# A change to a kernel

A Trainium2 kernel in Tile. Each change is traced through the code before it is run; then its result is given, and at the end why.

## The inputs

From the reference program:

~~~python
D_MODEL = 4096
BATCH = 1
SEQ = 256
DEPTH = 1
DEC_BATCH = 1
DEC_SEQ = 64
PAST_LEN = 128
CHUNK = 64
Q_BLOCK = 128
PLE_DIM = 256
EPS = 1e-6
SB_HEADS = 16
SB_HEAD_DIM = 128
D_SB = SB_HEADS * SB_HEAD_DIM
SSD_HEADS = 32
SSD_HEAD_DIM = 64
D_SSD = SSD_HEADS * SSD_HEAD_DIM
SSD_GROUPS = 8
SSD_STATE = 128
SSD_HPG = SSD_HEADS // SSD_GROUPS
CONV_WIDTH = 4
CONV_CH = D_SSD + 2 * SSD_GROUPS * SSD_STATE
D_MIX = D_SB + D_SSD
N_IN = 4 * D_SB + CONV_CH + D_SSD + SSD_HEADS
_SPLITS = (D_SB, 2 * D_SB, 3 * D_SB, 4 * D_SB, 4 * D_SB + CONV_CH, 4 * D_SB + CONV_CH + D_SSD)
kernel_name = 'hymba_stickbreak_ssd_stream_step'
_drawn_inputs = setup_inputs
def setup_inputs(seed: int = 0) -> dict:
    key = jax.random.key(seed)
    ks = jax.random.split(key, 24)
    f32 = jnp.float32
    nrm = lambda k, shape, s=1.0: jax.random.normal(k, shape, f32) * s
    gain = lambda k, n: 1.0 + 0.01 * jax.random.normal(k, (DEPTH, n), f32)
    dt0 = jnp.exp(jax.random.uniform(ks[13], (DEPTH, SSD_HEADS), f32) * (jnp.log(0.1) - jnp.log(0.001)) + jnp.log(0.001))
    return {
        'x_prompt': nrm(ks[0], (BATCH, SEQ, D_MODEL)),
        'x_sample': nrm(ks[1], (DEC_BATCH, DEC_SEQ, D_MODEL)),
        'cache_k': nrm(ks[2], (DEPTH, DEC_BATCH, PAST_LEN, SB_HEADS, SB_HEAD_DIM)),
        'cache_v': nrm(ks[3], (DEPTH, DEC_BATCH, PAST_LEN, SB_HEADS, SB_HEAD_DIM)),
        'state_conv': nrm(ks[4], (DEPTH, DEC_BATCH, CONV_WIDTH - 1, CONV_CH)),
        'state_ssd': nrm(ks[5], (DEPTH, DEC_BATCH, SSD_HEADS, SSD_HEAD_DIM, SSD_STATE), 0.5),
        'p_prompt': nrm(ks[6], (DEPTH, BATCH, SEQ, PLE_DIM)),
        'p_sample': nrm(ks[7], (DEPTH, DEC_BATCH, DEC_SEQ, PLE_DIM)),
        'norm_pre': gain(ks[8], D_MODEL),
        'norm_post': gain(ks[9], D_MODEL),
        'w_in': nrm(ks[10], (DEPTH, D_MODEL, N_IN), D_MODEL ** -0.5),
        'conv_w': nrm(ks[11], (DEPTH, CONV_WIDTH, CONV_CH), CONV_WIDTH ** -0.5),
        'conv_b': nrm(ks[12], (DEPTH, CONV_CH), 0.01),
        'dt_bias': dt0 + jnp.log(-jnp.expm1(-dt0)),
        'a_log': jnp.log(jax.random.uniform(ks[14], (DEPTH, SSD_HEADS), f32, 1.0, 16.0)),
        'd_skip': gain(ks[15], SSD_HEADS),
        'sb_norm': gain(ks[16], D_SB),
        'ssd_norm': gain(ks[17], D_SSD),
        'w_out': nrm(ks[18], (DEPTH, D_MIX, D_MODEL), D_MIX ** -0.5),
        'w_ple_gate': nrm(ks[19], (DEPTH, D_MODEL, D_MODEL), D_MODEL ** -0.5),
        'w_ple_proj': nrm(ks[20], (DEPTH, PLE_DIM, D_MODEL), PLE_DIM ** -0.5),
        'ple_norm': gain(ks[21], D_MODEL),
    }
def setup_inputs(seed=0):
    import zlib
    import numpy as np
    out = dict(_drawn_inputs(seed))
    spreads = {}
    factors = {'norm_pre': 3.609,
     'norm_post': 119.056,
     'conv_b': 14.35,
     'd_skip': 200.0,
     'sb_norm': 200.0,
     'ssd_norm': 200.0,
     'ple_norm': 200.0,
     'state_ssd': 3.822}
    for name, (base, spread) in spreads.items():
        noise = np.random.default_rng([zlib.crc32(name.encode()), seed]).standard_normal(out[name].shape)
        drawn = base * np.exp(spread * noise) if base else spread * noise
        out[name] = __import__('jax').numpy.asarray(drawn.astype(out[name].dtype))
    for name, factor in factors.items():
        out[name] = (out[name] * factor).astype(out[name].dtype)
    return out
~~~

## The kernel

This version passes the check below.

~~~python
import math
from contextlib import ExitStack
import concourse.bass as bass
import concourse.tile as tile
from concourse import mybir
from concourse.masks import make_identity
from concourse._compat import with_exitstack
F32 = mybir.dt.float32
F32R = mybir.dt.float32r
AF = mybir.ActivationFunctionType
ALU = mybir.AluOpType
PSUM = bass.MemoryType.PSUM
DRAM = bass.MemoryType.DRAM
P = 128
D = 4096
TP = 256
TS = 64
T = TP + TS
NK = D // P
KG = 4
NG = NK // KG
NCOL = 256
SSDH = 32
EPS = 1e-6
OFF_K, OFF_V, OFF_G = 2048, 4096, 6144
OFF_X, OFF_B, OFF_C, OFF_Z, OFF_DT = 8192, 10240, 11264, 12288, 14336
PLE = 256
WIN = ((0, 128), (128, 256), (192, 320))
XE = 323
XS = 259
WINX = ((0, 128), (128, 256), (195, 323))
MASKED = -(2.0 ** 100)
CLAMP = -87.0
@with_exitstack
def hymba_step(
    ctx: ExitStack, tc: tile.TileContext,
    x_prompt, x_sample, cache_k, cache_v, state_conv, state_ssd, p_prompt, p_sample,
    norm_pre, norm_post, w_in, conv_w, conv_b, dt_bias, a_log, d_skip, sb_norm, ssd_norm,
    w_out, w_ple_gate, w_ple_proj, ple_norm,
    y_prompt, y_sample, k_prompt, v_prompt, conv_prompt, ssd_prompt,
    k_sample, v_sample, conv_sample, ssd_sample,
):
    nc = tc.nc
    V, S, G, PE, SY = nc.vector, nc.scalar, nc.gpsimd, nc.tensor, nc.sync
    const = ctx.enter_context(tc.tile_pool(name="const", bufs=1))
    statp = ctx.enter_context(tc.tile_pool(name="statp", bufs=4))
    actp = ctx.enter_context(tc.tile_pool(name="actp", bufs=NG))
    wp = ctx.enter_context(tc.tile_pool(name="wp", bufs=3))
    ps = ctx.enter_context(tc.tile_pool(name="ps", bufs=4, space=PSUM))
    dram = ctx.enter_context(tc.tile_pool(name="dram", bufs=1, space=DRAM))
    phase = ExitStack()
    const1 = phase.enter_context(tc.tile_pool(name="const1", bufs=1))
    pool = {"wk": phase.enter_context(tc.tile_pool(name="wk1", bufs=1)),
            "ug": phase.enter_context(tc.tile_pool(name="ug1", bufs=4)), "w": 13, "cols": 328}
    S.preload_act_table_set("natural_log_exp_and_others")
    def small(shape=None, dtype=F32):
        return pool["wk"].tile(list(shape or (P, pool["cols"])), dtype, tag="w", name="w", bufs=pool["w"])
    def big(dtype=F32):
        return pool["wk"].tile([P, 512], dtype, tag="b", name="b", bufs=7)
    def nat():
        return pool["wk"].tile([P, 3, P], F32, tag="nat", name="nat", bufs=6)
    def keep(cols=328):
        return pool["wk"].tile([P, cols], F32, tag="keep", name="keep", bufs=8)
    def aux():
        return ps.tile([P, 512], F32, tag="aux", name="aux", bufs=4)
    def group():
        return pool["ug"].tile([P, KG, T], F32, tag="ug", name="ug")
    def stat(shape=(P, T)):
        return statp.tile(list(shape), F32, tag="stat", name="stat")
    ident = const.tile([P, P], F32, name="ident")
    make_identity(nc, ident)
    ones = const.tile([P, P], F32, name="ones")
    V.memset(ones, 1.0)
    ones_r = const1.tile([P, P], F32R, name="ones_r")
    V.tensor_copy(ones_r, ones)
    eps = const.tile([P, 1], F32, name="eps")
    V.memset(eps, EPS)
    tiny = const.tile([P, 1], F32, name="tiny")
    V.memset(tiny, 2.0 ** -62)
    shift = const.tile([P, 1], F32, name="shift")
    V.memset(shift, -62.0 * math.log(2.0))
    gt = const1.tile([P, P], F32, name="gt")
    G.memset(gt, 1.0)
    G.affine_select(out=gt, in_=gt, compare_op=ALU.is_gt, fill=0.0, base=0, pattern=[[-1, P]], channel_multiplier=1)
    ident_r = const.tile([P, P], F32R, name="ident_r")
    V.tensor_copy(ident_r, ident)
    gt_r = const1.tile([P, P], F32R, name="gt_r")
    V.tensor_copy(gt_r, gt)
    fold = const1.tile([64, 32], F32, name="fold")
    V.tensor_add(fold, ident[0:64, 0:32], ident[0:64, 32:64])
    cap = const1.tile([P, 512], F32, name="cap")
    G.memset(cap, -MASKED)
    for c0, n, base in ((0, 128, 0), (320, 128, 0), (448, 64, 64)):
        G.affine_select(out=cap[:, c0:c0 + n], in_=cap[:, c0:c0 + n], compare_op=ALU.is_gt,
                        fill=MASKED, base=base, pattern=[[1, n]], channel_multiplier=-1)
    G.memset(cap[0:64, 448:512], MASKED)
    le = const1.tile([P, 448], F32, name="le")
    G.memset(le, 1.0)
    for c0, n, base in ((0, 128, 0), (256, 128, 0), (384, 64, 64)):
        G.affine_select(out=le[:, c0:c0 + n], in_=le[:, c0:c0 + n], compare_op=ALU.is_ge,
                        fill=0.0, base=base, pattern=[[1, n]], channel_multiplier=-1)
    G.memset(le[0:64, 384:448], 0.0)
    late = const1.tile([P, 1], F32, name="late")
    G.memset(late, 1.0)
    G.memset(late[0:64, :], 0.0)
    def columns(pool_, parts, name):
        rows = small((P, P))
        r = 0
        for ap in parts:
            n = ap.shape[0]
            SY.dma_start(rows[r:r + n, :], ap)
            r += n
        pt = aux()
        PE.transpose(pt[:, 0:r], rows[0:r, :], ident[0:r, 0:r])
        out = pool_.tile([P, r], F32, name=name)
        V.tensor_copy(out, pt[:, 0:r])
        return out
    def rowsof(ap):
        return ap.rearrange("(t p) -> t p", p=P)
    n_pre = columns(const, [rowsof(norm_pre[0])], "n_pre")
    def weights(src, kg, c0, nk=KG):
        raw = wp.tile([P, nk, NCOL], F32, tag="raw", name="raw", bufs=4)
        SY.dma_start(raw, src[kg * nk * P:(kg + 1) * nk * P, c0:c0 + NCOL].rearrange("(k p) c -> p k c", p=P))
        hi = wp.tile([P, nk, NCOL], F32R, tag="whi", name="whi")
        lo = wp.tile([P, nk, NCOL], F32R, tag="wlo", name="wlo")
        S.copy(hi, raw)
        V.tensor_sub(lo, raw, hi.bitcast(F32))
        return hi, lo
    def three(out, whi, wlo, xhi, xlo, start, stop):
        PE.matmul(out, whi, xhi, start=start, stop=False)
        PE.matmul(out, whi, xlo, start=False, stop=False)
        PE.matmul(out, wlo, xhi, start=False, stop=stop)
    pending = []
    def start(gen, delay=0):
        pending.append([gen, delay])
    def tick():
        for p in list(pending):
            if p[1] > 0:
                p[1] -= 1
                continue
            try:
                p[1] = (next(p[0]) or 1) - 1
            except StopIteration:
                pending.remove(p)
    def drain():
        while pending:
            tick()
    def project(specs, acts, nk=KG, order=range(NG), ticks=True):
        accs = [[ps.tile([P, 512], F32, tag=tag, name="acc", bufs=4)[:, 0:T] for _ in range(2)] for *_, tag in specs]
        ahead = weights(specs[0][0], order[0], specs[0][1], nk)
        for kg in order:
            xhi, xlo = acts(kg)
            for n, ((src, c0, _), acc) in enumerate(zip(specs, accs)):
                if n == 1 and kg != order[-1]:
                    acts(order[order.index(kg) + 1])
                whi, wlo = ahead or weights(src, kg, c0, nk)
                ahead = None
                for f in range(2):
                    for j in range(nk):
                        fs = slice(f * P, (f + 1) * P)
                        three(acc[f], whi[:, j, fs], wlo[:, j, fs], xhi[:, j, :], xlo[:, j, :],
                              kg == order[0] and j == 0, kg == order[-1] and j == nk - 1)
            if ticks:
                tick()
        return accs
    def act_group():
        return (actp.tile([P, KG, T], F32R, tag="ahi", name="ahi"),
                actp.tile([P, KG, T], F32R, tag="alo", name="alo"))
    def rsqrt_mean(out, total, n, shape):
        v, t = stat(shape), stat(shape)
        S.activation(out, total, AF.Ln, scale=1.0 / n, bias=eps)
        V.tensor_scalar(v, total, 1.0 / n, EPS, ALU.mult, ALU.add)
        S.activation(out, out, AF.Exp, scale=-0.5)
        V.tensor_mul(t, out, out)
        V.scalar_tensor_tensor(out=t, in0=t, scalar=-0.5, in1=v, op0=ALU.mult, op1=ALU.mult)
        V.scalar_tensor_tensor(out=out, in0=t, scalar=1.5, in1=out, op0=ALU.add, op1=ALU.mult)
    def factor_of(sqs, n):
        r = stat()
        pt = aux()
        for i, sq in enumerate(sqs):
            PE.matmul(pt[:, 0:T], ones, sq, start=i == 0, stop=i == len(sqs) - 1)
        rsqrt_mean(r, pt[:, 0:T], n, (P, T))
        return r
    def square(sq, t, soon):
        if soon:
            S.activation(sq, t, AF.Square)
        else:
            G.tensor_mul(sq, t, t)
    class Squares:
        def __init__(self, count):
            self.count, self.n, self.sum, self.apart = count, 0, stat(), []
        def add(self, make):
            soon = self.n >= self.count - 2
            if self.n == 0:
                make(self.sum, soon)
            else:
                sq = small()[:, 0:T]
                make(sq, soon)
                if self.n < self.count - 1:
                    G.tensor_add(self.sum, self.sum, sq)
                else:
                    self.apart.append(sq)
            self.n += 1
        def parts(self):
            return [self.sum] + self.apart
    xt_dram = dram.tile([P, NK, T], F32, name="xt_dram")
    u_dram = dram.tile([P, 16, T], F32, name="u_dram")
    ssq = const1.tile([P, 3, NG], F32, name="ssq")
    G.memset(ssq, 1.0)
    h_groups = []
    def load_h(g):
        if g < len(h_groups):
            return h_groups[g]
        cs = slice(g * KG * P, (g + 1) * KG * P)
        xs = []
        for w in range(3):
            n = 64 if w == 2 else P
            x = big()
            SY.dma_start(x[0:n, :], x_sample[0][:, cs] if w == 2 else x_prompt[0][w * P:(w + 1) * P, cs])
            xs.append(x)
        xr = group()
        ahi, alo = act_group()
        for j in range(KG):
            kt = g * KG + j
            js = slice(j * P, (j + 1) * P)
            pt = aux()
            PE.transpose(pt[:, 0:128], xs[0][:, js], ident)
            PE.transpose(pt[:, 128:256], xs[1][:, js], ident)
            PE.transpose(pt[:, 256:320], xs[2][0:TS, js], ident[0:TS, 0:TS])
            if j % 2:
                S.copy(xr[:, j, :], pt[:, 0:T])
            else:
                V.tensor_copy(xr[:, j, :], pt[:, 0:T])
            S.activation(ahi[:, j, :], xr[:, j, :], AF.Copy, scale=n_pre[:, kt:kt + 1])
            V.scalar_tensor_tensor(out=alo[:, j, :], in0=xr[:, j, :], scalar=n_pre[:, kt:kt + 1],
                                   in1=ahi[:, j, :].bitcast(F32), op0=ALU.mult, op1=ALU.subtract)
        SY.dma_start(xt_dram[:, g * KG:(g + 1) * KG, :], xr)
        for w in range(3):
            n = 64 if w == 2 else P
            S.activation(xs[w][0:n, :], xs[w][0:n, :], AF.Square, accum_out=ssq[0:n, w, g:g + 1])
        h_groups.append((ahi, alo))
        if g == NG - 1:
            token_factors()
        return h_groups[g]
    rx = const1.tile([P, T], F32, name="rx")
    def token_factors():
        rxn, tot = (const1.tile([P, 3], F32, name=n) for n in ("rxn", "tot"))
        V.reduce_sum(tot, ssq, axis=mybir.AxisListType.X)
        rsqrt_mean(rxn, tot, D, (P, 3))
        pt = aux()
        for w, (a, b) in enumerate(((0, 128), (128, 256), (256, 320))):
            n = b - a
            diag = small((P, P))
            V.tensor_scalar_mul(diag[0:n, 0:n], ident[0:n, 0:n], rxn[0:n, w:w + 1])
            PE.matmul(pt[:, a:b], ones[0:n, :], diag[0:n, 0:n], start=True, stop=True)
        V.tensor_copy(rx, pt[:, 0:T])
    qkv0 = project([(w_in[0], 0, "acc"), (w_in[0], OFF_K, "acc"), (w_in[0], OFF_V, "aux")], load_h)
    vec1 = columns(const, [rowsof(norm_post[0]), rowsof(ple_norm[0]), rowsof(conv_b[0])], "vec1")
    n_post, n_ple, cvb = (vec1[:, i * 32:(i + 1) * 32] for i in range(3))
    vec2 = columns(const1, [rowsof(sb_norm[0]), rowsof(ssd_norm[0])]
                   + [rowsof(state_conv[0, 0, j]) for j in range(3)], "vec2")
    n_sb, n_ssd = vec2[:, 0:16], vec2[:, 16:32]
    vec3 = columns(const1, [rowsof(conv_w[0, j]) for j in range(4)], "vec3")
    def gate_in(g):
        e = small()[:, 0:g.shape[-1]]
        V.tensor_scalar_max(e, g, CLAMP)
        return e
    def gate_out(es, vals, outs):
        rs = [small()[:, 0:e.shape[-1]] for e in es]
        for e in es:
            S.activation(e, e, AF.Exp, scale=-1.0)
        for e, r in zip(es, rs):
            S.activation(r, e, AF.Ln, scale=2.0 ** -62, bias=tiny)
        for r in rs:
            S.activation(r, r, AF.Exp, scale=-1.0, bias=shift)
        for e, r in zip(es, rs):
            V.scalar_tensor_tensor(out=e, in0=e, scalar=1.0, in1=r, op0=ALU.add, op1=ALU.mult)
        for e, r in zip(es, rs):
            V.scalar_tensor_tensor(out=r, in0=e, scalar=2.0, in1=r, op0=ALU.subtract, op1=ALU.mult)
        for r, val, out in zip(rs, vals, outs):
            V.scalar_tensor_tensor(out=out, in0=r, scalar=-1.0, in1=val, op0=ALU.mult, op1=ALU.mult)
    def silu(g):
        gate_out([gate_in(g)], [g], [g])
    u_groups = [None] * 8
    usq = [Squares(16), None]
    def put_u(i, ap_mul):
        if i % KG == 0:
            u_groups[i // KG] = group()
        if i == 16:
            usq[1] = Squares(16)
        u = u_groups[i // KG][:, i % KG, :]
        ap_mul(u)
        usq[i // 16].add(lambda sq, soon: square(sq, u, soon))
        if i >= 16 and i % KG == KG - 1:
            SY.dma_start(u_dram[:, i - 16 - KG + 1:i - 16 + 1, :], u_groups[i // KG])
    def to_rows(t, h, dst_p, dst_s, n):
        yield 1
        pt = aux()
        for w, (a, b) in enumerate(WIN):
            PE.transpose(pt[:, w * P:(w + 1) * P], t[:, a:b], ident)
        S.copy(n, pt[:, 0:3 * P].rearrange("p (w d) -> p w d", w=3))
        SY.dma_start(dst_p[0, 0].rearrange("(w p) h d -> p w h d", p=P)[:, :, h, :], n[:, 0:2, :])
        SY.dma_start(dst_s[0, 0, :, h, :], n[64:128, 2, :])
    def heads(ip):
        c0 = ip * NCOL
        hs = (ip * 2, ip * 2 + 1)
        qs, kts, vns, gss = [], [], [], []
        if ip == 0:
            q_accs, k_accs, v_accs = qkv0
        else:
            (q_accs,) = project([(w_in[0], c0, "acc")], load_h)
        for acc in q_accs:
            q = small()[:, 0:T]
            V.scalar_tensor_tensor(out=q, in0=acc, scalar=float(P) ** -0.5, in1=rx, op0=ALU.mult, op1=ALU.mult)
            qs.append(q)
        if ip:
            (k_accs,) = project([(w_in[0], OFF_K + c0, "acc")], load_h)
        for i, acc in enumerate(k_accs):
            t = small()[:, 0:T]
            V.tensor_mul(t, acc, rx)
            kts.append(t)
            start(to_rows(t, hs[i], k_prompt, k_sample, nat()), i)
        cks, cvs = [], []
        for h in hs:
            ck, cv = keep(P), keep(P)
            SY.dma_start(ck, cache_k[0, 0, :, h, :])
            SY.dma_start(cv, cache_v[0, 0, :, h, :])
            cks.append(ck)
            cvs.append(cv)
        if ip:
            (v_accs,) = project([(w_in[0], OFF_V + c0, "acc")], load_h)
        for i, acc in enumerate(v_accs):
            t = small()[:, 0:T]
            V.tensor_mul(t, acc, rx)
            vns.append(nat())
            start(to_rows(t, hs[i], v_prompt, v_sample, vns[i]), 2 * i)
            start(stick(hs[i], i, qs[i], kts[i], vns[i], cks[i], cvs[i], gss), 4 * i)
        if ip == 7:
            start(premix())
        for acc in project([(w_in[0], OFF_G + c0, "acc")], load_h)[0]:
            gr = small()[:, 0:T]
            V.tensor_mul(gr, acc, rx)
            silu(gr)
            gss.append(gr)
    def stick(h, i, q, k, vn, ck, cv, gss):
        pt = aux()
        PE.transpose(pt[:, 0:P], ck, ident)
        ckt = keep(P)
        S.copy(ckt, pt[:, 0:P])
        yield 1
        z = aux()
        PE.matmul(z[:, 0:256], k[:, 0:128], q[:, 0:256], start=True, stop=True)
        PE.matmul(z[:, 256:320], ckt, q[:, 256:320], start=True, stop=True)
        PE.matmul(z[:, 320:448], k[:, 128:256], q[:, 128:256], start=True, stop=True)
        PE.matmul(z[:, 448:512], k[:, 192:320], q[:, 256:320], start=True, stop=True)
        zm, l, sp = big(), big(), big()
        V.tensor_tensor(out=zm, in0=z, in1=cap, op=ALU.min)
        S.activation(l, zm, AF.Abs)
        S.activation(l, l, AF.Exp, scale=-1.0)
        S.activation(l, l, AF.Ln, bias=1.0)
        V.scalar_tensor_tensor(out=sp, in0=zm, scalar=0.0, in1=l, op0=ALU.max, op1=ALU.add)
        V.scalar_tensor_tensor(out=zm, in0=zm, scalar=0.0, in1=l, op0=ALU.min, op1=ALU.subtract)
        hi, lo = big(F32R), big(F32R)
        S.copy(hi, sp)
        V.tensor_sub(lo, sp, hi.bitcast(F32))
        yield 2
        later = aux()
        PE.matmul(later, gt_r, hi, start=True, stop=False)
        PE.matmul(later[:, 128:320], ones_r, hi[:, 320:512], start=False, stop=False)
        PE.matmul(later, gt_r, lo, start=False, stop=False)
        PE.matmul(later[:, 128:320], ones_r, lo[:, 320:512], start=False, stop=True)
        V.tensor_sub(zm, zm, later)
        S.activation(sp, zm, AF.Exp)
        yield 1
        while len(gss) <= i:
            yield 1
        o = aux()
        PE.matmul(o[:, 0:256], vn[:, 0, :], sp[:, 0:256], start=True, stop=False)
        PE.matmul(o[:, 128:256], vn[:, 1, :], sp[:, 320:448], start=False, stop=True)
        PE.matmul(o[:, 256:320], cv, sp[:, 256:320], start=True, stop=False)
        PE.matmul(o[:, 256:320], vn[:, 2, :], sp[:, 448:512], start=False, stop=True)
        put_u(h, lambda u: V.tensor_mul(u, o[:, 0:T], gss[i]))
    dt = const1.tile([P, 3, SSDH], F32, name="dt")
    dta = const1.tile([P, 3, SSDH], F32, name="dta")
    dend = const1.tile([P, 3, SSDH], F32, name="dend")
    dtah = const1.tile([P, 3, SSDH], F32R, name="dtah")
    dtal = const1.tile([P, 3, SSDH], F32R, name="dtal")
    bd = const1.tile([P, 16], F32, name="bd")
    dsk = const1.tile([P, 16], F32, name="dsk")
    ctail = const1.tile([P, 6, 32], F32, name="ctail")
    def steps():
        dtb = small((P, SSDH))
        SY.dma_start(dtb, dt_bias[0:1, :].broadcast_to([P, SSDH]))
        al = small((P, SSDH))
        SY.dma_start(al, a_log[0:1, :].broadcast_to([P, SSDH]))
        S.activation(al, al, AF.Exp)
        dpair = d_skip[0].rearrange("(u h) -> h u", h=2)
        for half in range(2):
            SY.dma_start(dsk[half * 64:(half + 1) * 64, :], dpair[half:half + 1, :].broadcast_to([64, 16]))
        dt_acc = aux()[:, 0:T]
        for kg in range(NG):
            part = small((P, KG, SSDH))
            SY.dma_start(part, w_in[0][kg * KG * P:(kg + 1) * KG * P,
                                       OFF_DT:OFF_DT + SSDH].rearrange("(k p) c -> p k c", p=P))
            hl = big(F32R).rearrange("p (k c) -> p k c", k=KG)
            G.memset(hl[:, :, 64:128].bitcast(F32), 0.0)
            S.copy(hl[:, :, 0:32], part)
            V.tensor_sub(hl[:, :, 32:64], part, hl[:, :, 0:32].bitcast(F32))
            yield 1
            for j in range(KG):
                for i, x in enumerate(load_h(kg)):
                    PE.matmul(dt_acc, hl[:, j, :], x[:, j, :], start=kg == j == i == 0,
                              stop=kg == NG - 1 and j == KG - 1 and i == 1)
        both = small()[0:64, 0:T]
        V.tensor_mul(both, dt_acc[0:64, :], rx[0:64, :])
        yield 1
        pt = aux()
        acc = pt[:, 0:3 * SSDH].rearrange("p (w h) -> p w h", w=3)
        for w, (a, b) in enumerate(WIN):
            PE.matmul(acc[:, w, :], both[:, a:b], fold, start=True, stop=True)
        r = small()[:, 0:96]
        r3 = r.rearrange("p (w h) -> p w h", w=3)
        V.tensor_add(r3, acc, dtb.unsqueeze(1).broadcast_to([P, 3, SSDH]))
        e, s, s2, p = (small()[:, 0:96] for _ in range(4))
        S.activation(e, r, AF.Abs)
        S.activation(e, e, AF.Exp, scale=-1.0)
        V.tensor_scalar_add(s, e, 2.0)
        V.reciprocal(s, s)
        V.tensor_mul(s, s, e)
        V.tensor_mul(s2, s, s)
        V.tensor_scalar(p, s2, 2.0 / 17, 2.0 / 15, ALU.mult, ALU.add)
        for d in (13, 11, 9, 7, 5, 3, 1):
            V.tensor_mul(p, p, s2)
            V.tensor_scalar_add(p, p, 2.0 / d)
        V.tensor_mul(p, p, s)
        dt2 = dt.rearrange("p w h -> p (w h)")
        V.scalar_tensor_tensor(out=dt2, in0=r, scalar=0.0, in1=p, op0=ALU.max, op1=ALU.add)
        V.tensor_scalar_mul(dt[:, 2, :], dt[:, 2, :], late)
        for w in range(3):
            V.scalar_tensor_tensor(out=dta[:, w, :], in0=dt[:, w, :], scalar=-1.0, in1=al,
                                   op0=ALU.mult, op1=ALU.mult)
        S.copy(dtah, dta)
        V.tensor_sub(dtal, dta, dtah.bitcast(F32))
        yield 3
        pt = aux()
        acc = pt[:, 0:3 * SSDH].rearrange("p (w h) -> p w h", w=3)
        PE.matmul(acc[:, 0, :], gt, dta[:, 0, :], start=True, stop=False)
        PE.matmul(acc[:, 0, :], ones, dta[:, 1, :], start=False, stop=True)
        PE.matmul(acc[:, 1:3, :], gt, dta[:, 1:3, :], start=True, stop=True)
        S.activation(dend, acc, AF.Exp)
        pt = aux()
        d2 = dta[:, 2, :].rearrange("p (u h) -> p u h", h=2)
        for half in range(2):
            PE.matmul(pt[half * 64:(half + 1) * 64, 0:16], ones[:, 0:64], d2[:, :, half], start=True, stop=True)
        S.activation(bd, pt[:, 0:16], AF.Exp)
    def conv(acc, ct, out):
        ext = small()
        G.memset(ext[:, 0:3], 0.0)
        G.tensor_copy(ext[:, 259:262], vec2[:, 32:128].rearrange("p (j t) -> p j t", t=32)[:, :, ct])
        V.tensor_mul(ext[:, 3:259], acc[:, 0:256], rx[:, 0:256])
        V.tensor_mul(ext[:, 262:326], acc[:, 256:320], rx[:, 256:320])
        G.tensor_copy(ctail[:, 0:3, ct], ext[:, 256:259])
        G.tensor_copy(ctail[:, 3:6, ct], ext[:, 323:326])
        c = small()[:, 0:XE]
        V.tensor_scalar(c, ext[:, 0:XE], vec3[:, ct:ct + 1], cvb[:, ct:ct + 1], ALU.mult, ALU.add)
        for j in range(1, 4):
            V.scalar_tensor_tensor(out=c, in0=ext[:, j:j + XE], scalar=vec3[:, j * 32 + ct:j * 32 + ct + 1],
                                   in1=c, op0=ALU.mult, op1=ALU.add)
        gate_out([gate_in(c)], [c], [out])
    def natural(src):
        pt = aux()
        for w, (a, b) in enumerate(WINX):
            PE.transpose(pt[:, w * P:(w + 1) * P], src[:, a:b], ident)
        return pt[:, 0:3 * P].rearrange("p (w d) -> p w d", w=3)
    def ssd_pair(gp):
        bcs = []
        for off, ct0 in ((OFF_B, 16), (OFF_C, 24)):
            for i, acc in enumerate(project([(w_in[0], off + gp * NCOL, "acc")], load_h)[0]):
                t = keep()
                conv(acc, ct0 + gp * 2 + i, t[:, 0:XE])
                bcs.append(t)
        made = [{}, {}]
        for i in range(2):
            start(group_prep(gp * 2 + i, bcs[i], bcs[2 + i], made[i]), 4 * i)
        for i in range(2):
            ssd_group(gp * 2 + i, made[i])
    def group_prep(g, bt, ct, made):
        h0 = small((P, 2, P))
        SY.dma_start(h0, state_ssd[0, 0].rearrange("(u a) p n -> (a p) u n", a=2)[:, g * 2:g * 2 + 2, :])
        yield 1
        bn = nat()
        S.copy(bn, natural(bt))
        yield 1
        pt = aux()
        for i in range(2):
            PE.transpose(pt[:, i * P:(i + 1) * P], h0[:, i, :], ident)
        h0t = small((P, 2, P))
        S.copy(h0t, pt[:, 0:256].rearrange("p (u n) -> p u n", u=2))
        yield 1
        pt = aux()
        PE.matmul(pt[:, 0:256], bt[:, 0:128], ct[:, 0:256], start=True, stop=True)
        PE.matmul(pt[:, 256:384], bt[:, 128:256], ct[:, 128:256], start=True, stop=True)
        PE.matmul(pt[:, 384:448], bt[:, 195:323], ct[:, XS:XE], start=True, stop=True)
        cb = big()
        V.tensor_mul(cb[:, 0:448], pt[:, 0:448], le)
        G.tensor_copy(cb[:, 448:512], ct[:, XS:XE])
        made.update(h0=h0, h0t=h0t, bn=bn, cb=cb)
    def ssd_group(g, made):
        ys, zs = {}, []
        for i, acc in enumerate(project([(w_in[0], OFF_X + g * NCOL, "acc")], load_h)[0]):
            t = keep()
            conv(acc, g * 2 + i, t[:, 0:XE])
            start(ssd_heads(g * 2 + i, i, t, made, ys), 2 + 2 * i)
        for i, acc in enumerate(project([(w_in[0], OFF_Z + g * NCOL, "acc")], load_h)[0]):
            z = small()[:, 0:T]
            V.tensor_mul(z, acc, rx)
            silu(z)
            zs.append(z)
        start(put_units(g, ys, zs))
    def put_units(g, ys, zs):
        for i in range(2):
            while i not in ys:
                yield 1
            put_u(16 + g * 2 + i, lambda u: V.tensor_mul(u, ys[i], zs[i]))
    def ssd_heads(u, i, xt, made, ys):
        while not made:
            yield 1
        cb, bn, h0, h0t = made["cb"], made["bn"], made["h0"][:, i, :], made["h0t"][:, i, :]
        xn = natural(xt)
        hs = slice(2 * u, 2 * u + 2)
        xdt, xde = nat(), nat()
        for w in range(3):
            def wide(t):
                return t[:, w, hs].unsqueeze(2).broadcast_to([P, 2, 64])
            def split(t):
                return t[:, w, :].rearrange("p (h d) -> p h d", h=2)
            V.tensor_mul(split(xdt), split(xn), wide(dt))
            V.tensor_mul(split(xde), split(xdt), wide(dend))
        wts = []
        for half in range(2):
            h = 2 * u + half
            gh, gl = big(F32R), big(F32R)
            for out, part in ((gh, dtah), (gl, dtal)):
                for c0, c1, w in ((0, 256, 0), (256, 384, 1), (384, 448, 2)):
                    V.tensor_scalar_mul(out[:, c0:c1], le[:, c0:c1], part[:, w, h:h + 1].bitcast(F32))
            yield 1
            if half == 0:
                st = aux()
                PE.matmul(st[:, 0:P], xde[:, 0, :], bn[:, 0, :], start=True, stop=False)
                PE.matmul(st[:, 0:P], xde[:, 1, :], bn[:, 1, :], start=False, stop=True)
                PE.matmul(st[:, P:2 * P], xde[:, 2, :], bn[:, 2, :], start=True, stop=True)
                so = small((P, 2, P))
                S.copy(so[:, 0, :], st[:, 0:P])
                V.scalar_tensor_tensor(out=so[:, 1, :], in0=h0, scalar=bd[:, u:u + 1], in1=st[:, P:2 * P],
                                       op0=ALU.mult, op1=ALU.add)
                for k, dst in enumerate((ssd_prompt, ssd_sample)):
                    SY.dma_start(dst[0, 0].rearrange("(u a) p n -> (a p) u n", a=2)[:, u, :], so[:, k, :])
            df = aux()
            PE.matmul(df[:, 0:448], gt_r, gh[:, 0:448], start=True, stop=False)
            PE.matmul(df[:, 0:448], gt_r, gl[:, 0:448], start=False, stop=False)
            PE.matmul(df[:, 128:256], ones_r, gh[:, 256:384], start=False, stop=False)
            PE.matmul(df[:, 128:256], ones_r, gl[:, 256:384], start=False, stop=True)
            PE.matmul(df[:, 448:512], ones_r, gh[:, 384:448], start=True, stop=False)
            PE.matmul(df[:, 448:512], ones_r, gl[:, 384:448], start=False, stop=True)
            wt = big()
            S.activation(wt, df, AF.Exp)
            V.tensor_mul(wt, wt, cb)
            wts.append(wt)
        yield 1
        y = aux()
        for half, wt in enumerate(wts):
            ph = slice(half * 64, half * 64 + 64)
            PE.matmul(y[ph, 0:256], xdt[:, 0, ph], wt[:, 0:256], start=True, stop=False)
            PE.matmul(y[ph, 128:256], xdt[:, 1, ph], wt[:, 256:384], start=False, stop=True)
            PE.matmul(y[ph, 256:320], xdt[:, 2, ph], wt[:, 384:448], start=True, stop=False)
            PE.matmul(y[ph, 256:320], h0t[:, ph], wt[:, 448:512], start=False, stop=True)
        out = small()[:, 0:T]
        for a, b, xo in ((0, 256, 0), (256, 320, XS)):
            V.scalar_tensor_tensor(out=out[:, a:b], in0=xt[:, xo:xo + b - a], scalar=dsk[:, u:u + 1],
                                   in1=y[:, a:b], op0=ALU.mult, op1=ALU.add)
        ys[i] = out
    factors = {}
    def ssd_factor():
        while usq[1].n < 16:
            yield 1
        yield 4
        factors["ssd"] = factor_of(usq[1].parts(), 2048)
    start(steps())
    heads(0)
    for gp in range(4):
        ssd_pair(gp)
    start(ssd_factor())
    def conv_tails():
        yield 1
        for i, dst in enumerate((conv_prompt, conv_sample)):
            pt = aux()
            PE.transpose(pt[0:96, 0:P], ctail[:, 3 * i:3 * i + 3, :].rearrange("p j t -> p (j t)"), ident)
            co = small()[0:96, 0:P]
            S.copy(co, pt[0:96, 0:P])
            SY.dma_start(dst[0, 0].rearrange("j (t p) -> (j t) p", p=P), co)
    start(conv_tails())
    mixed = (4, 5, 6, 7, 0, 1, 2, 3)
    m_parts = {}
    u_rows = {}
    def fetch_u(g):
        if 4 <= g < NG and g not in u_rows:
            u_rows[g] = [nat().rearrange("p w d -> p (w d)")[:, 0:T] for _ in range(KG)]
            for j, u in enumerate(u_rows[g]):
                SY.dma_start(u, u_dram[:, g * KG + j - 16, :])
    def load_mix(g):
        if g in m_parts:
            return m_parts[g]
        if g == 0:
            drain()
            factors["sb"] = factor_of(usq[0].parts(), 2048)
        fetch_u(g)
        ahi, alo = act_group()
        for j in range(KG):
            i = g * KG + j
            if i < 16:
                u, nw, r = u_groups[g][:, j, :], n_sb[:, i:i + 1], factors["sb"]
            else:
                u, nw, r = u_rows[g][j], n_ssd[:, i - 16:i - 15], factors["ssd"]
            V.scalar_tensor_tensor(out=u, in0=u, scalar=nw, in1=r, op0=ALU.mult, op1=ALU.mult)
            S.copy(ahi[:, j, :], u)
            V.tensor_sub(alo[:, j, :], u, ahi[:, j, :].bitcast(F32))
        m_parts[g] = (ahi, alo)
        fetch_u(g + 1)
        return m_parts[g]
    def premix():
        fetch_u(mixed[0])
        yield 4
        for g in mixed[:2]:
            load_mix(g)
            yield 2
    for ip in range(1, 8):
        heads(ip)
    m_joint = project([(w_out[0], 0, "acc"), (w_out[0], NCOL, "acc"), (w_out[0], 2 * NCOL, "aux")], load_mix, order=mixed)
    phase.close()
    pool["wk"] = ctx.enter_context(tc.tile_pool(name="wk2", bufs=1))
    pool["ug"] = ctx.enter_context(tc.tile_pool(name="ug2", bufs=NG))
    pool["w"], pool["cols"] = 10, T
    def two(dtype=F32, bufs=4):
        return pool["wk"].tile([P, 2, T], dtype, tag="two", name="two", bufs=bufs)
    phi, plo = (pool["wk"].tile([P, 2, T], F32R, tag="pl", name="pl", bufs=2) for _ in range(2))
    def load_p():
        pa = two()[:, :, 0:PLE]
        SY.dma_start(pa, p_prompt[0, 0].rearrange("(w p) c -> p w c", p=P))
        pb = two()[0:TS, 0, 0:PLE]
        SY.dma_start(pb, p_sample[0, 0])
        yield 6
        for j in range(2):
            js = slice(j * P, (j + 1) * P)
            pt = aux()
            PE.transpose(pt[:, 0:128], pa[:, 0, js], ident)
            PE.transpose(pt[:, 128:256], pa[:, 1, js], ident)
            PE.transpose(pt[:, 256:320], pb[:, js], ident[0:TS, 0:TS])
            S.copy(phi[:, j, :], pt[:, 0:T])
            V.tensor_sub(plo[:, j, :], pt[:, 0:T], phi[:, j, :].bitcast(F32))
    start(load_p())
    m_groups = []
    msq = Squares(NK)
    def put_m(f, acc):
        if f % KG == 0:
            m_groups.append(group())
        msq.add(lambda sq, _: S.activation(sq, acc, AF.Square))
        S.activation(m_groups[-1][:, f % KG, :], acc, AF.Copy, scale=n_post[:, f:f + 1])
    for fp in range(16):
        accs = m_joint[fp] if fp < 3 else project([(w_out[0], fp * NCOL, "acc")], load_mix, order=mixed)[0]
        for i, acc in enumerate(accs):
            put_m(fp * 2 + i, acc)
    embedded = []
    def embed():
        fp = len(embedded)
        (accs,) = project([(w_ple_proj[0], fp * NCOL, "aux")], lambda kg: (phi, plo), nk=2, order=(0,), ticks=False)
        e = pool["wk"].tile([P, 2, T], F32, tag="e", name="e", bufs=5)
        for i, acc in enumerate(accs):
            S.copy(e[:, i, :], acc)
        embedded.append([e[:, 0, :], e[:, 1, :]])
    embed()
    r_m = factor_of(msq.parts(), D)
    for _ in range(4):
        embed()
    x_parts = []
    def load_x2(g):
        if g < len(x_parts):
            return x_parts[g]
        ahi, alo = act_group()
        mg = m_groups[g]
        for j in range(KG):
            if j % 2 == 0:
                xt = two()
                SY.dma_start(xt, xt_dram[:, g * KG + j:g * KG + j + 2, :])
            m = mg[:, j, :]
            V.tensor_mul(m, m, r_m)
            (G if j % 2 else V).tensor_add(m, m, xt[:, j % 2, :])
            S.copy(ahi[:, j, :], m)
            V.tensor_sub(alo[:, j, :], m, ahi[:, j, :].bitcast(F32))
        x_parts.append((ahi, alo))
        return x_parts[g]
    pairs, g_rows = [], []
    gsq = Squares(NK)
    def put_pair(fp, gates, es):
        t = two()
        gate_out(gates, es, gates)
        for i, s in enumerate(gates):
            gsq.add(lambda sq, soon: square(sq, s, soon))
        for i, s in enumerate(gates):
            S.activation(t[:, i, :], s, AF.Copy, scale=n_ple[:, fp * 2 + i:fp * 2 + i + 1])
        pairs.append(t)
        start(to_token_rows(fp, t), 5)
    def to_token_rows(fp, t):
        if fp % 2 == 0:
            g_rows.append(group().rearrange("p k t -> p (k t)"))
        rows, half = g_rows[fp // 2], fp % 2
        pt = aux()
        for i in range(2):
            for w in range(2):
                PE.transpose(pt[:, w * NCOL + i * P:w * NCOL + (i + 1) * P], t[:, i, w * P:(w + 1) * P], ident)
        S.copy(rows[:, 0:1024].rearrange("p (w a c) -> p w a c", w=2, a=2)[:, :, half, :],
               pt.rearrange("p (w c) -> p w c", w=2))
        if half:
            pt = aux()
            for i in range(2):
                PE.transpose(pt[:, i * P:(i + 1) * P], t[:, i, TP - 64:T], ident)
                PE.transpose(pt[0:64, i * P:(i + 1) * P], pairs[fp - 1][:, i, TP:T], ident)
            S.copy(rows[:, 1024:1280], pt[:, 0:NCOL])
        yield 1
    joint = project([(w_ple_gate[0], 0, "acc"), (w_ple_gate[0], NCOL, "acc"), (w_ple_gate[0], 2 * NCOL, "aux")], load_x2)
    units = []
    for gp in range(NG // 2):
        for g in (2 * gp, 2 * gp + 1):
            units += [(0, [g]), (1, [g])]
        units.append((2, [2 * gp, 2 * gp + 1]))
    def residual(n, tag="aux"):
        w, groups = units[n]
        px = ps.tile([P, 512], F32, tag=tag, name="px", bufs=4)
        for k, g in enumerate(groups):
            if w < 2:
                for j in range(KG):
                    for i, t in enumerate(x_parts[g]):
                        PE.matmul(px[:, j * P:(j + 1) * P], t[:, j, w * P:(w + 1) * P], ident_r,
                                  start=i == 0, stop=i == 1)
                continue
            for j in range(2):
                cs = slice((2 * k + j) * P, (2 * k + j + 1) * P)
                for i, t in enumerate(x_parts[g]):
                    PE.matmul(px[:, cs], t[:, 2 + j, TP - 64:T], ident_r, start=i == 0, stop=i == 1)
                for i, t in enumerate(x_parts[g]):
                    PE.matmul(px[0:64, cs], t[:, j, TP:T].bitcast(F32), ident, is_transpose=True,
                              start=i == 0, stop=i == 1)
        return px
    pxs = []
    def some_residuals(count):
        for _ in range(count):
            y = pool["wk"].tile([P, 2, T], F32, tag="e", name="y", bufs=5).rearrange("p a t -> p (a t)")[:, 0:512]
            S.copy(y, residual(len(pxs)))
            pxs.append(y)
            yield 2
    def put_joint():
        for fp in range(3):
            put_pair(fp, joint[fp], embedded[fp])
            yield 1
            embed()
            yield 1
    joint = [[gate_in(acc) for acc in accs] for accs in joint]
    start(put_joint())
    for fp in range(3, 16):
        if fp == 15:
            start(some_residuals(4), 1)
        (accs,) = project([(w_ple_gate[0], fp * NCOL, "acc")], load_x2)
        put_pair(fp, [gate_in(acc) for acc in accs], embedded[fp])
        if fp + 5 < 16:
            embed()
    def finish(n, px):
        w, groups = units[n]
        for k, g in enumerate(groups):
            cols = 512 if w < 2 else NCOL
            y = g_rows[g][:, w * 512:w * 512 + cols]
            V.scalar_tensor_tensor(out=y, in0=y, scalar=r_g[:, w:w + 1], in1=px[:, k * cols:(k + 1) * cols],
                                   op0=ALU.mult, op1=ALU.add)
            if w == 1:
                SY.dma_start(y_prompt[0][:, g * 512:(g + 1) * 512].rearrange("(w p) c -> p w c", p=P),
                             g_rows[g][:, 0:1024].rearrange("p (w c) -> p w c", w=2))
            elif w == 2:
                SY.dma_start(y_sample[0][:, g * 512:(g + 1) * 512].rearrange("t (a c) -> a t c", a=2), y)
    banks = 0
    for _ in range(4):
        banks += 1
        pxs.append(residual(len(pxs), ("acc", "aux")[banks % 2]))
    r_g = const.tile([P, 3], F32, name="r_g")
    total, last = gsq.parts()
    pt = aux()
    for w, (a, b) in enumerate(((0, 128), (128, 256), (256, 320))):
        for half in range(2 if w == 2 else 1):
            rows = pt[half * 64:half * 64 + b - a, w:w + 1]
            PE.matmul(rows, total[:, a:b], ones[:, 0:1], start=True, stop=False)
            PE.matmul(rows, last[:, a:b], ones[:, 0:1], start=False, stop=True)
    rsqrt_mean(r_g, pt[:, 0:3], D, (P, 3))
    drain()
    for n in range(len(units)):
        finish(n, pxs[n])
        if len(pxs) < len(units):
            banks += 1
            pxs.append(residual(len(pxs), ("acc", "aux")[banks % 2]))
_INS = ['x_prompt', 'x_sample', 'cache_k', 'cache_v', 'state_conv', 'state_ssd', 'p_prompt', 'p_sample',
        'norm_pre', 'norm_post', 'w_in', 'conv_w', 'conv_b', 'dt_bias', 'a_log', 'd_skip', 'sb_norm', 'ssd_norm',
        'w_out', 'w_ple_gate', 'w_ple_proj', 'ple_norm']
_OUTS = [((1, 256, 4096), 'float32'), ((1, 64, 4096), 'float32'),
         ((1, 1, 256, 16, 128), 'float32'), ((1, 1, 256, 16, 128), 'float32'),
         ((1, 1, 3, 4096), 'float32'), ((1, 1, 32, 64, 128), 'float32'),
         ((1, 1, 64, 16, 128), 'float32'), ((1, 1, 64, 16, 128), 'float32'),
         ((1, 1, 3, 4096), 'float32'), ((1, 1, 32, 64, 128), 'float32')]
def kernel(**inputs):
    import numpy as _np
    import concourse.bacc as _bacc
    import concourse.tile as _tile
    from concourse import mybir as _mybir
    from concourse.bass_utils import run_bass_kernel_spmd as _run
    nc = _bacc.Bacc("TRN2", target_bir_lowering=False, num_devices=1)
    arrays, args = {}, []
    for name in _INS:
        a = _np.ascontiguousarray(inputs[name])
        arrays[f"in_{name}_dram"] = a
        args.append(nc.dram_tensor(f"in_{name}_dram", a.shape, _mybir.dt.from_np(a.dtype), kind="ExternalInput").ap())
    for i, (shape, dtype) in enumerate(_OUTS):
        dt = _mybir.dt.from_np(_np.dtype(dtype))
        args.append(nc.dram_tensor(f"out_{i}_dram", shape, dt, kind="ExternalOutput").ap())
    with _tile.TileContext(nc) as tc:
        hymba_step(tc, *args)
    r = _run(nc, [arrays], core_ids=[0])
    return tuple(r.results[0][f"out_{i}_dram"] for i in range(len(_OUTS)))
~~~

## The check

Each version is built for the chip and then run in the instruction-level simulator with its race detector on. The run must end, and the outputs must be finite and agree with the reference within bounds. A version can fail by a data race, a semaphore race, a deadlock, NaN or inf, wrong values, a read of memory that it has not written, or a refusal by the build. The simulator fills memory that was never written with NaN and refuses most reads of bytes that still belong to an earlier tile. Tile gives a tile its slot at its first write; tiles of one tag take their slots in the order in which the code first writes them, while other ready work may be reordered; a deadlock over slots is found when the kernel is built. The race detector takes semaphore waits and drains, with what follows from them, as order. Queue order serves between TensorE's matmuls and transposes, except in the row-tile case below; on another engine it does not order a compute instruction's write after an earlier compute instruction's read, whatever the distance. It also counts as data races, when nothing orders them, two engines on one PSUM bank and 32-partition quadrant, reads included; two matmuls from different row tiles of one tiling mode into one bank and quadrant; and two Pool instructions in which different Q7 cores both read or both write the same 16 partitions, the cores being counted from each operand's start partition. A wait on an engine's compute instruction covers its earlier compute instructions. Most reads of SBUF or PSUM bytes last written under another tensor's name are refused, padding included.

## Change 1, to the kernel above

~~~diff
--- before.py
+++ after.py
@@ -383,8 +383,8 @@
     dt = const1.tile([P, 3, SSDH], F32, name="dt")
     dta = const1.tile([P, 3, SSDH], F32, name="dta")
     dend = const1.tile([P, 3, SSDH], F32, name="dend")
-    dtah = const1.tile([P, 3, SSDH], F32R, name="dtah")
-    dtal = const1.tile([P, 3, SSDH], F32R, name="dtal")
+    off = const1.tile([P, SSDH, 8], F32, name="off")
+    sums_dram = dram.tile([SSDH, 512], F32, name="sums_dram")
     bd = const1.tile([P, 16], F32, name="bd")
     dsk = const1.tile([P, 16], F32, name="dsk")
     ctail = const1.tile([P, 6, 32], F32, name="ctail")
@@ -439,9 +439,35 @@
         for w in range(3):
             V.scalar_tensor_tensor(out=dta[:, w, :], in0=dt[:, w, :], scalar=-1.0, in1=al,
                                    op0=ALU.mult, op1=ALU.mult)
-        S.copy(dtah, dta)
-        V.tensor_sub(dtal, dta, dtah.bitcast(F32))
+        tri, rest, after, first = (small((P, P)) for _ in range(4))
+        G.memset(tri, 1.0)
+        G.affine_select(out=tri, in_=tri, compare_op=ALU.is_ge, fill=0.0, base=0, pattern=[[1, P]],
+                        channel_multiplier=-1)
+        G.memset(tri[0:64, 64:128], 0.0)
+        V.tensor_scalar_mul(after, gt, -1.0)
+        V.tensor_copy(rest, after)
+        V.memset(rest[64:128, 0:64], 0.0)
+        V.tensor_copy(rest[:, 64:128], tri[:, 64:128])
+        V.memset(first, 0.0)
+        V.memset(first[0:64, :], -1.0)
         yield 3
+        pt = aux()
+        PE.matmul(pt[0:32, 0:128], dta[:, 0, :], tri, start=True, stop=True)
+        PE.matmul(pt[0:32, 128:256], dta[:, 1, :], tri, start=True, stop=True)
+        PE.matmul(pt[0:32, 256:320], dta[:, 2, :], tri[:, 64:128], start=True, stop=True)
+        sums = big()
+        S.copy(sums[0:32, 0:256], pt[0:32, 0:256])
+        V.tensor_copy(sums[0:32, 256:448], pt[0:32, 128:320])
+        V.tensor_copy(sums[0:32, 448:512], pt[0:32, 256:320])
+        SY.dma_start(sums_dram, sums[0:32, :])
+        pt = aux()
+        acc = pt[:, 0:7 * SSDH].rearrange("p (k h) -> p k h", k=7)
+        for k, mat, w in ((0, tri, 0), (1, rest, 0), (4, tri, 1), (5, rest, 1), (6, tri, 2), (2, after, 0)):
+            PE.matmul(acc[:, k, :], mat, dta[:, w, :], start=True, stop=True)
+        PE.matmul(acc[:, 3, :], after, dta[:, 0, :], start=True, stop=False)
+        PE.matmul(acc[:, 3, :], first, dta[:, 1, :], start=False, stop=True)
+        V.tensor_copy(off[:, :, 0:7], acc.rearrange("p k h -> p h k"))
+        G.memset(off[:, :, 7:8], 0.0)
         pt = aux()
         acc = pt[:, 0:3 * SSDH].rearrange("p (w h) -> p w h", w=3)
         PE.matmul(acc[:, 0, :], gt, dta[:, 0, :], start=True, stop=False)
@@ -536,44 +562,37 @@
                 return t[:, w, :].rearrange("p (h d) -> p h d", h=2)
             V.tensor_mul(split(xdt), split(xn), wide(dt))
             V.tensor_mul(split(xde), split(xdt), wide(dend))
-        wts = []
+        sums = []
         for half in range(2):
-            h = 2 * u + half
-            gh, gl = big(F32R), big(F32R)
-            for out, part in ((gh, dtah), (gl, dtal)):
-                for c0, c1, w in ((0, 256, 0), (256, 384, 1), (384, 448, 2)):
-                    V.tensor_scalar_mul(out[:, c0:c1], le[:, c0:c1], part[:, w, h:h + 1].bitcast(F32))
-            yield 1
-            if half == 0:
-                st = aux()
-                PE.matmul(st[:, 0:P], xde[:, 0, :], bn[:, 0, :], start=True, stop=False)
-                PE.matmul(st[:, 0:P], xde[:, 1, :], bn[:, 1, :], start=False, stop=True)
-                PE.matmul(st[:, P:2 * P], xde[:, 2, :], bn[:, 2, :], start=True, stop=True)
-                so = small((P, 2, P))
-                S.copy(so[:, 0, :], st[:, 0:P])
-                V.scalar_tensor_tensor(out=so[:, 1, :], in0=h0, scalar=bd[:, u:u + 1], in1=st[:, P:2 * P],
-                                       op0=ALU.mult, op1=ALU.add)
-                for k, dst in enumerate((ssd_prompt, ssd_sample)):
-                    SY.dma_start(dst[0, 0].rearrange("(u a) p n -> (a p) u n", a=2)[:, u, :], so[:, k, :])
-            df = aux()
-            PE.matmul(df[:, 0:448], gt_r, gh[:, 0:448], start=True, stop=False)
-            PE.matmul(df[:, 0:448], gt_r, gl[:, 0:448], start=False, stop=False)
-            PE.matmul(df[:, 128:256], ones_r, gh[:, 256:384], start=False, stop=False)
-            PE.matmul(df[:, 128:256], ones_r, gl[:, 256:384], start=False, stop=True)
-            PE.matmul(df[:, 448:512], ones_r, gh[:, 384:448], start=True, stop=False)
-            PE.matmul(df[:, 448:512], ones_r, gl[:, 384:448], start=False, stop=True)
-            wt = big()
-            S.activation(wt, df, AF.Exp)
-            V.tensor_mul(wt, wt, cb)
-            wts.append(wt)
+            t = big()
+            SY.dma_start(t, sums_dram[2 * u + half:2 * u + half + 1, :].broadcast_to([P, 512]))
+            sums.append(t)
+        yield 1
+        st = aux()
+        PE.matmul(st[:, 0:P], xde[:, 0, :], bn[:, 0, :], start=True, stop=False)
+        PE.matmul(st[:, 0:P], xde[:, 1, :], bn[:, 1, :], start=False, stop=True)
+        PE.matmul(st[:, P:2 * P], xde[:, 2, :], bn[:, 2, :], start=True, stop=True)
+        so = small((P, 2, P))
+        S.copy(so[:, 0, :], st[:, 0:P])
+        V.scalar_tensor_tensor(out=so[:, 1, :], in0=h0, scalar=bd[:, u:u + 1], in1=st[:, P:2 * P],
+                               op0=ALU.mult, op1=ALU.add)
+        for k, dst in enumerate((ssd_prompt, ssd_sample)):
+            SY.dma_start(dst[0, 0].rearrange("(u a) p n -> (a p) u n", a=2)[:, u, :], so[:, k, :])
+        for half, t in enumerate(sums):
+            t8 = t.rearrange("p (k c) -> p k c", k=8)
+            V.tensor_sub(t8, t8, off[:, 2 * u + half, :].unsqueeze(2).broadcast_to([P, 8, 64]))
+            V.tensor_scalar_min(t, t, 0.0)
+            S.activation(t, t, AF.Exp)
+            V.tensor_mul(t, t, cb)
         yield 1
         y = aux()
-        for half, wt in enumerate(wts):
-            ph = slice(half * 64, half * 64 + 64)
-            PE.matmul(y[ph, 0:256], xdt[:, 0, ph], wt[:, 0:256], start=True, stop=False)
-            PE.matmul(y[ph, 128:256], xdt[:, 1, ph], wt[:, 256:384], start=False, stop=True)
-            PE.matmul(y[ph, 256:320], xdt[:, 2, ph], wt[:, 384:448], start=True, stop=False)
-            PE.matmul(y[ph, 256:320], h0t[:, ph], wt[:, 448:512], start=False, stop=True)
+        pieces = ((0, 256, 0, 0, True, False), (128, 256, 256, 1, False, True),
+                  (256, 320, 384, 2, True, False), (256, 320, 448, 3, False, True))
+        for a, b, c, w, first_, last_ in pieces:
+            for half, wt in enumerate(sums):
+                ph = slice(half * 64, half * 64 + 64)
+                PE.matmul(y[ph, a:b], h0t[:, ph] if w == 3 else xdt[:, w, ph], wt[:, c:c + b - a],
+                          start=first_, stop=last_)
         out = small()[:, 0:T]
         for a, b, xo in ((0, 256, 0), (256, 320, XS)):
             V.scalar_tensor_tensor(out=out[:, a:b], in0=xt[:, xo:xo + b - a], scalar=dsk[:, u:u + 1],
~~~

### Trace

1. The diff, hunk by hunk.
 - Hunk 1: `dtah`, `dtal` leave `const1`; `off` [P,32,8] enters `const1`, and `sums_dram` [32,512] enters the DRAM pool.
 - Hunk 2, in `steps`: four `w` tiles (`tri`, `rest`, `after`, `first`) live across `yield 3`; two new `aux` banks, one `b` tile `sums`, a DMA to `sums_dram`, and writes to `off`.
 - Hunk 3, in `ssd_heads`: `gh`, `gl`, `df`, `wt` go. Two `b` tiles are loaded by broadcast DMA, then subtracted, clamped, exponentiated and multiplied by `cb`. One yield fewer. The `y` matmuls alternate halves.

2. Matrices. `tri` keeps 1 where i − p ≥ 0, and `G.memset(tri[0:64, 64:128], 0.0)` makes it an inclusive cumulative sum inside each 64-row chunk. `after` is −gt, which is −1 for p > s. `rest` is `after` with rows 64:128 of columns 0:64 zeroed, and `tri` in columns 64:128. `first` is −1 on rows 0:64. Every cell is written before PE reads it. The Pool operations all start at partition 0, so the Q7 core counts agree.

3. Columns of `sums`. `pt[0:32, 0:320]` gets three matmuls, all with start and M=32. A later start clears bits only, and none of these accumulates. Columns 0:256 come from pt 0:256, columns 256:448 from pt 128:320, and columns 448:512 from pt 256:320. All 512 columns of rows 0:32 are written, so the DMA of `sums[0:32, :]` reads nothing unwritten.

4. Does sums − off equal the old `df`? The old value is the sum of dta over s < p ≤ t.
 - k=0 (t 0..63): off is the chunk's cumulative sum at s, giving cum(t) − cum(s).
 - k=1 (t 64..127): for s < 64, off is −Σ over s<p<64; for s ≥ 64 it is the second chunk's cumulative sum at s. Both are right.
 - k=2: off is −Σ p>s of dta0. Correct for the first chunk of window 1.
 - k=3: the same, plus `first` on `dta[:, 1, :]`, which is minus the whole first chunk of window 1. Correct.
 - k=4 and 5 repeat 0 and 1 with w=1. For k=6, `dta[:, 2, :]` is zero on rows below 64 through `late`, and column t means row 64+t, matching `tri[:, 64:128]`.
 - k=7: off is 0, so the full cumulative sum decays the state, as `ones_r` on `gh[:, 384:448]` did.
 All eight agree.

5. Masked cells: can a positive difference overflow? For k=0 and s ≥ 64 the difference mixes chunks and can be positive. `V.tensor_scalar_min(t, t, 0.0)` bounds it before Exp, and `cb` is zero there through `le`. True unmasked differences are never positive, so the clamp does not bend them. No inf.

6. Precision. The old form summed only the terms between s and t; the new one subtracts two chunk sums. The operands are F32 (`dta`, `tri`), not split. dt_bias is the inverse softplus of 0.001 to 0.1, so most dt are small; chunk sums of hundreds to a few thousand leave roughly 1e-5 to 1e-4 in the exponent for the fastest heads. The check's bound is not printed. Chunks of 64 keep the sums short. This is a small open risk.

7. `acc` with seven slots. Each `acc[:, k, :]` uses start; only k=3 accumulates, and its two matmuls are last and adjacent. Per the Trainium skill's PSUM page, another start in the same bank × quadrant between them would clear the bits; in code order none does. Their operands are written three ticks earlier. Columns reach 224 of 512.
 `V.tensor_copy(off[:, :, 0:7], acc.rearrange("p k h -> p h k"))` reads PSUM on VectorE, which is legal. Pool's memset fills slice 7 in SBUF. Every slice of `off` has its writer.

8. Engines on one bank: `S.copy(sums[0:32, 0:256], pt...)` and two VectorE copies read the same bank. Would that collide? Tile serialises same-bank pairs of two engines within a tensor, reads included. Closed.

9. `w` slots (13). With `qkv0` already projected, `heads(0)` gives ticks 1–8, one per `kg` trip of `steps`. Tick 9 makes `both`; tick 10 makes dt and the four matrices; `yield 3` resumes at tick 13, inside the B projection. Both sticks finish at tick 9, so q, k and gate tiles are past their last uses by tick 10. Counting `dtb`, `al`, `both`, `r`, `e`, `s`, `s2`, `p` as all live gives 8 at most; then four matrices cross ticks 11–12. `conv` allocates only after tick 16. No slot cycle.

10. `b` slots (7). At tick 13 `sums` is alone. Later there are two `cb` tiles and, per unit, two loaded tiles. In the Z projection unit 0 (delay 2) runs ticks 3, 4, 5 and unit 1 (delay 4) ticks 5, 6, 7; unit 0 precedes unit 1 in `pending`. Peak is 4, below the former demand. `aux` falls too, since the two `df` tiles go.

11. DRAM order. `SY.dma_start(sums_dram, sums[0:32, :])` is at tick 13; the first `sums_dram[2 * u + half:...]` read comes in group 0's Z projection. Rows run 0 to 31 for u = 0..15. The Trainium skill's DMA page says one queue does not order a read after an earlier DMA's write. `sums_dram` is a Tile tile, so the dependency becomes a completion wait, and the bytes keep their name. The row broadcast repeats only a source, which is allowed.

12. `off[:, 2 * u + half, :].unsqueeze(2).broadcast_to([P, 8, 64])` matches `t8`. The subtraction is in place at identical addresses; both inputs start at partition 0. `t` has all 512 columns from the DMA.

13. `y` pieces. Half 0 writes partitions 0:64, half 1 64:128. Does half 1's start clear half 0's open group? The zero region is the bank × the quadrants written: quadrants 0–1 against 2–3, so no. Within a half the order remains start 0:256, add 128:256, start 256:320, add 256:320. The contraction is 128 rows, so there is one row tile.

14. Space. Fixed pools: `wp` 40960, `actp` 81920, `statp` 5120, `wk1` 17056+14336+9216+10496 = 51104, `ug1` 20480: 199584. `const` 2072 with `r_g`, old `const1` 10748. The total is 212404. The change removes 768 and adds 1024, giving 212660 against about 208 KiB. Rounding seven tiny tiles to 32 bytes adds 172: 212832. It fits with next to nothing spare; other reserved bytes are not printed, so this is a real though small risk. Phase 2 is untouched.

15. Removed readers: `gt_r` and `ones_r` remain for `stick`; nothing else names `dtah` or `dtal`. `put_units` waits on `ys`, which is still set once per unit.

16. Weighing. No certain fault is found. The riskiest new access is the broadcast read of `sums_dram`, closed by Tile's tracked write at tick 13. The leftover risks are the narrow SBUF margin and cancellation in the chunk sums. The forecast is that the version will pass.

Verdict before the run: it passes the check (chance of passing: 82 in 100).

### Result

The version passed the check.

## Why change 1 passed

A near version produced NaN or inf:

~~~text
NonfiniteError: dt.float32@b_2947_set:[[512, 128], [1, 512]]_acted has 1242 nonfinite elements, 1.8951416015625%
~~~

From that version to this one:

~~~diff
--- before.py
+++ after.py
@@ -582,6 +582,7 @@
             t8 = t.rearrange("p (k c) -> p k c", k=8)
             V.tensor_sub(t8, t8, off[:, 2 * u + half, :].unsqueeze(2).broadcast_to([P, 8, 64]))
+            V.tensor_scalar_min(t, t, 0.0)
             S.activation(t, t, AF.Exp)
-            V.scalar_tensor_tensor(out=t, in0=t, scalar=1.0, in1=cb, op0=ALU.min, op1=ALU.mult)
+            V.tensor_mul(t, t, cb)
         yield 1
         y = aux()
~~~

The rewrite gets each decay exponent as a chunk sum at t minus `off` at s. Where s is not after t, that difference equals the old masked sum and is not positive apart from rounding. In the cells masked by `le`, it can be a large positive number: inside one chunk with s > t, it is minus a sum of negative `dta`. fp32 Exp overflows a little above 88. `cb` is zero in those cells, but it is applied only after Exp, so the mask alone cannot prevent an inf.

`V.tensor_scalar_min(t, t, 0.0)` bounds the argument before `S.activation(t, t, AF.Exp)`, so every result is at most 1 and the product with zero stays zero.

The near version clamped later, with `scalar=1.0` and `ALU.min` after Exp. Its message names a `b` tensor, `_acted`, with 1242 nonfinite elements; over 128 × 512 = 65536 that is 1.895%. This points to the Exp output, likely in those masked cells, before the min could act. The deciding rule is the check's: nothing nonfinite in an activation's result, even on the way. On a chip the late min would likely turn inf into 1 and the mask into 0; not run.

The trace in hindsight. The forecast was right. Step 5 decided it: the min stands before Exp and bounds the masked cells. It cites only the cross-chunk case, s ≥ 64 at k=0; cells with s > t inside one chunk are positive too, and the same line covers them. Recounts agree: `steps` resumes at tick 13, the `b` demand in the Z projection is 4, and space totals 212660 bytes, or 212832 rounded, against about 208 KiB. The pass settles two open doubts for this check, step 6's cancellation and step 14's margin. Step 6 rested on an unprinted bound, and step 14 on unprinted reserved bytes.

To carry over. When a masked exponent is rebuilt as a difference of cumulative sums, check the sign in the masked cells, and that the bound comes before Exp, since this check rejects an intermediate inf even if a later min and mask would remove it.
